# A change to a kernel

A Trainium2 kernel in raw Bass. Each change is traced through the code before it is run; then its result is given, and at the end why.

## The inputs

From the reference program:

~~~python
D_MODEL = 1024
BATCH = 1
SEQ = 512
DEPTH = 2
GRID_W = 64
CTX_LEN = 256
N_MIXERS = 3
RW_HEAD = 64
RW_HEADS = D_MODEL // RW_HEAD
RW_DECAY_LORA = 64
RW_AAA_LORA = 64
RW_GATE_LORA = 128
AT_HEAD = 128
AT_Q_HEADS = D_MODEL // AT_HEAD
AT_KV_HEADS = 2
Q_BLOCK = 128
ROPE_BASE = 10000.0
NA_HEAD = 64
NA_HEADS = D_MODEL // NA_HEAD
WIN_H = 8
WIN_W = 16
D_FF = -(-8 * D_MODEL // (3 * 256)) * 256
N_RWKV = len(range(0, DEPTH, N_MIXERS))
N_GQA = len(range(1, DEPTH, N_MIXERS))
N_NA = len(range(2, DEPTH, N_MIXERS))
RMS_EPS = 1e-6
LNX_EPS = 64e-5
NORM_EPS = 1e-12
kernel_name = "hybrid_rwkv7_gqa_natten_prefix_dit"
~~~

The reference program's inputs, by name, type and shape:

~~~text
x: float32 [1, 512, 1024]
c: float32 [1, 1024]
ctx: float32 [1, 256, 1024]
c_ctx: float32 [1024]
mod_w: float32 [2, 1024, 6144]
mod_b: float32 [2, 6144]
norm_mix: float32 [2, 1024]
norm_ffn: float32 [2, 1024]
ff_w1: float32 [2, 1024, 2816]
ff_w3: float32 [2, 1024, 2816]
ff_w2: float32 [2, 2816, 1024]
rw_mu: float32 [1, 6, 1024]
rw_wr: float32 [1, 1024, 1024]
rw_wk: float32 [1, 1024, 1024]
rw_wv: float32 [1, 1024, 1024]
rw_wo: float32 [1, 1024, 1024]
rw_w0: float32 [1, 2, 1024]
rw_w1: float32 [1, 2, 1024, 64]
rw_w2: float32 [1, 2, 64, 1024]
rw_a0: float32 [1, 2, 1024]
rw_a1: float32 [1, 2, 1024, 64]
rw_a2: float32 [1, 2, 64, 1024]
rw_g1: float32 [1, 1024, 128]
rw_g2: float32 [1, 128, 1024]
rw_kk: float32 [1, 1024]
rw_ka: float32 [1, 1024]
rw_rk: float32 [1, 16, 64]
rw_lnx_g: float32 [1, 1024]
rw_lnx_b: float32 [1, 1024]
at_wq: float32 [1, 1024, 1024]
at_wk: float32 [1, 1024, 256]
at_wv: float32 [1, 1024, 256]
at_wo: float32 [1, 1024, 1024]
at_gq: float32 [1, 128]
at_gk: float32 [1, 128]
na_wqkv: float32 [0, 1024, 3072]
na_wo: float32 [0, 1024, 1024]
na_gq: float32 [0, 64]
na_gk: float32 [0, 64]
na_rpb: float32 [0, 16, 15, 31]
~~~

## The kernel

This version passes the check below. Parts that the changes do not touch are left out, as marked.

~~~python
import collections
from contextlib import ExitStack
import numpy as np
import concourse.bass as bass
from concourse import mybir
F32 = mybir.dt.float32
F32R = mybir.dt.float32r
ALU = mybir.AluOpType
ACT = mybir.ActivationFunctionType
AX = mybir.AxisListType.X
P = 128
D = 1024
CT = D // P
CTX, LAT = 256, 512
TOK = CTX + LAT
SEGS = ((0, CTX), (CTX, LAT))
HALF_TOK = TOK // 2
PAD = TOK + 1
PAD_BLOCKS = ((0, HALF_TOK + 2), (HALF_TOK + 1, HALF_TOK))
# ... lines 20 to 23 left out
NCH = TOK // CH
# ... lines 25 to 28 left out
PMODB, PC, PGQ, PGK = 0, 96, 112, 113
PMU = 114
# ... lines 31 to 34 left out
PKEEP, PHALF = PC, PC + CT
# ... lines 36 to 39 left out
        self.eng, self.sem, self.off, self.n, self.outer = eng, sem, 0, 0, []
# ... lines 41 to 51 left out
def signal(eng, ins, sem, value):
    ins.then_inc(sem, 1)
    eng.wait_ge(sem, value)
def need(eng, sem, n):
    if not isinstance(n, int) or n > 0:
        eng.wait_ge(sem, n)
# ... lines 58 to 65 left out
class Core:
# ... lines 67 to 69 left out
    def sb(self, name, shape):
        return self.ctx.enter_context(self.nc.sbuf_tensor(name, shape, F32))
    def sem(self, name):
        return self.ctx.enter_context(self.nc.semaphore(name))
# ... lines 74 to 81 left out
MOD_EARLY = 8
MOD_SHARE = 14
MOD_ROWS = 32
MOD_DEEP, MOD_PARTS = 2, 2
class Modulation:
    def __init__(self, c, ctx, d, name, deep, batches, parts, before=None):
# ... lines 88 to 92 left out
        self.loaded, (self.product, self.copied, self.turned, self.stored) = c.mod_loaded, c.mod_sems
# ... lines 94 to 110 left out
    def load(self, sp, n, i):
        piece = self.parts * (n - self.first) + i
        need(sp, self.product, self.done_pieces + piece - self.deep + 1)
        l, at = n // (MOD_BLOCKS // 2), n % (MOD_BLOCKS // 2) * MOD_W
        sp.dma_start(self.raw[piece % self.deep][:], self.src[l][:, self.tiles * i:self.tiles * (i + 1), at:at + MOD_W])\
            .then_inc(self.loaded[piece % self.deep], 16)
    def multiply(self, pe, n):
# ... lines 118 to 121 left out
        at = 2 * (MOD_SHARE - 1 - slot)
        for i in range(self.parts):
# ... lines 124 to 126 left out
            for j in range(self.tiles):
                k = self.tiles * i + j
                column = 32 * (k % 4)
# ... lines 130 to 140 left out
    def copy(self, act, batch):
        act.wait_ge(self.product, self.done_pieces + self.parts * (sum(self.batches[batch]) - self.first))
        need(act, self.turned, self.done_batches + batch)
        self.nc.scalar.copy(self.row[:], self.bank(batch)[:, 0:MOD_W]).then_inc(self.copied, 1)
    def store(self, dve, batch):
# ... lines 146 to 149 left out
        mod = by_block(c.mod[:].rearrange("p l m r -> p (l m) r")[:, 2 * first:2 * (first + count), :])
        turned = self.bank(batch)[:, MOD_W:MOD_W + 2 * MOD_ROWS].rearrange("p (q n r) -> p n q r", q=2, r=2)[:, 0:count]
        bias = c.par[:, PMODB + 2 * first:PMODB + 2 * (first + count)].unsqueeze(2).to_broadcast([P, 2 * count, 2])
        self.nc.vector.tensor_tensor(mod, turned, by_block(bias), ALU.add).then_inc(self.stored, 1)
    def gain(self, dve, l, kind, base, r):
# ... lines 155 to 161 stand in the diff
    with ExitStack() as ctx:
        sb = lambda n, s: ctx.enter_context(nc.sbuf_tensor(n, s, F32))
        sem = c.passing
# ... lines 165 to 168 left out
        mods = Modulation(c, ctx, d, "mod0", 8, ((0, MOD_EARLY),), 2)
        rows_loaded, first_loaded = [sem(f"par_loaded{n}") for n in range(3)], sem("ident_loaded")
        x_loaded = [sem("ctx_loaded"), sem("x_loaded")]
        rows_turned, rows_copied, consts, gated, less = (sem(n) for n in (
            "par_turned", "par_copied", "constants", "cond_silu", "less_made"))
        squared, rooted, inverted = (sem(n) for n in ("x_squared", "x_rooted", "x_inverted"))
# ... lines 175 to 182 stand in the diff
             row_of(d["c_ctx"]), d["at_gq"], d["at_gk"]],
# ... lines 184 to 187 left out
            + [d[n].rearrange("a (m p) -> (a m) p", p=P) for n in ("rw_lnx_g", "rw_lnx_b")],
# ... lines 189 to 195 stand in the diff
            at = 0
# ... lines 197 to 199 left out
        with nc.Block() as block:
            @block.sync
            def _(sp):
# ... lines 203 to 205 left out
                sp.dma_start(xt[:, 2:T, :], d["x"][0].rearrange("(t p) e -> p t e", p=P)).then_inc(x_loaded[1], 16)
# ... lines 207 to 209 left out
                for n in range(MOD_EARLY):
# ... lines 211 to 219 stand in the diff
            def _(pe):
# ... lines 221 to 249 left out
                turn_rows(1, c.bank[7])
# ... lines 251 to 266 stand in the diff
            def _(dve):
                v = nc.vector
                def copy_rows(n, at, bank, order):
                    dve.wait_ge(rows_turned, order)
                    v.tensor_copy(c.par[:, at:at + sizes[n]], bank[:, 0:sizes[n]]).then_inc(rows_copied, 1)
                v.memset(c.cond[:], 0.0).then_inc(consts, 1)
                v.memset(c.ones[:], 1.0).then_inc(consts, 1)
                v.memset(c.eps[:, 0:1], 1e-6).then_inc(consts, 1)
                v.memset(c.eps[:, 1:2], 64e-5).then_inc(consts, 1)
                for at in (0, CTX + 1, PAD + 1):
                    v.memset(a[:, :, at:at + 1], 0.0).then_inc(consts, 1)
                copy_rows(0, 0, c.bank[0], 1)
                dve.wait_ge(first_loaded, 16)
                v.tensor_reduce(c.fold[:], c.ident[:].rearrange("p (j m) -> p m j", m=MOD_ROWS), AX, ALU.add)\
                    .then_inc(consts, 1)
# ... lines 282 to 294 left out
                v.tensor_scalar(c.par[:, PLESS:PLESS + CT], c.par[:, PKA:PKA + CT], -1.0, 1.0, ALU.mult, ALU.add).then_inc(less, 1)
                dve.wait_ge(gated, 1)
# ... lines 297 to 328 stand in the diff
                act.wait_ge(rows_copied, 1)
                nc.scalar.activation(c.cond[:, :, 2 * MOD_SHARE - 2:2 * MOD_SHARE].rearrange("p k r -> p r k"),
                                     c.par[:, PC:PC + 16].rearrange("p (r k) -> p r k", k=CT), ACT.Silu).then_inc(gated, 1)
# ... lines 332 to 335 left out
                act.wait_ge(squared, T)
                nc.scalar.activation(std[:], squares[:], ACT.Sqrt, scale=1.0 / D, bias=c.eps[:, 0:1]).then_inc(rooted, 1)
# ... lines 338 to 352 stand in the diff
    LATENT, CONTEXT = 4, 5
# ... lines 354 to 378 left out
    def sums(self, pe):
# ... lines 380 to 406 left out
    def scale(self, dve, k):
# ... lines 408 to 410 left out
        for at, n in self.segs:
# ... lines 412 to 415 left out
    def shift(self, k, at):
        return self.c.mod[:, self.layer, 24 * self.kind + k, (1 if at == 0 else 0):(2 if at == 0 else 1)]
    def high(self, act, k):
        for q, (at, n) in enumerate(self.segs):
# ... lines 420 to 423 left out
        for q, (at, n) in enumerate(self.segs):
# ... lines 425 to 431 left out
        self.at, self.width, self.segs, self.sums, self.spread = at, width, segs, sums, spread
        self.cols = slice(at, at + width)
        self.blocks = range(at // P, (at + width) // P)
class HalvedNorm:
    def __init__(self, c, ctx, name, h, layer, kind, hi, lo, halves, plain=None):
        sem = lambda n: ctx.enter_context(c.nc.semaphore(f"{name}_{n}"))
# ... lines 438 to 444 left out
        self.normed, self.rounded, self.plain_made, self.rest = (each(n) for n in ("normed", "rounded", "plain", "rest"))
# ... lines 446 to 464 left out
    def sums(self, pe, b):
# ... lines 466 to 493 left out
    def scale(self, dve, k, b):
# ... lines 495 to 502 left out
        for at, n, r in side.segs:
# ... lines 504 to 507 left out
    def shift(self, k, r):
        return self.c.mod[:, self.layer, 24 * self.kind + k, r:r + 1]
    def high(self, act, k, b):
        act.wait_ge(self.normed[b], k + 1)
        for at, n, r in self.halves[b].segs:
# ... lines 513 to 520 left out
        for at, n, r in self.halves[b].segs:
# ... lines 522 to 556 left out
class SplitWeights:
# ... lines 558 to 561 left out
        self.loaded, (self.rounded, self.rest, self.product) = c.weight_sems[0:2], c.weight_sems[2:5]
        self.at, self.loads = c.weight_units, c.weight_loads
        c.weight_units, c.weight_loads = c.weight_units + units, [c.weight_loads[s] + loads[s] for s in range(2)]
    def free(self, sp, n):
        need(sp, self.rest, self.at + n - 1)
    def load(self, sp, n, s, src):
        self.free(sp, n)
        sp.dma_start(self.raw[s][:, 0:src.shape[1], :], src).then_inc(self.loaded[s], 16)
# ... lines 570 to 574 left out
    def subtract(self, eng, n, s, k_tiles):
        eng.wait_ge(self.rounded, self.at + n + 1)
        signal(eng, eng.tensor_tensor(self.lo[s][:, 0:k_tiles, :], self.raw[s][:, 0:k_tiles, :],
                                                 self.hi[s][:, 0:k_tiles, :].bitcast(F32), ALU.subtract), self.rest,
               self.at + n + 1)
# ... lines 580 to 587 left out
        mm = pe.matmul(out, a, b, start=(first and n == 0), stop=(last and n == 2), skip_group_check=onto)
    return mm
def rwkv_inputs(c, d, a, xx, pre, mix_lo0, w_raw, hidden, full, dram, mods_before):
    nc = c.nc
    with ExitStack() as ctx:
        sb = lambda n, s, dt=F32: ctx.enter_context(nc.sbuf_tensor(n, s, dt))
        done_before, sem = c.leave(), c.passing
        UNITS = 3 * CT
        HALF_K = CT // 2
# ... lines 597 to 605 stand in the diff
        mods = Modulation(c, ctx, d, "mod1", MOD_DEEP, batches, MOD_PARTS, mods_before)
        gains = sem("norm_gains")
# ... lines 608 to 612 left out
        shifted, mixed, mix_rounded, mix_rest = (sem(n) for n in ("shifted", "mixed", "mix_rounded", "mix_rest"))
# ... lines 614 to 618 left out
        evac_lat, evac_ctx, kept = sem("proj_lat_copied"), sem("proj_ctx_copied"), sem("rkv_stored")
# ... lines 620 to 632 left out
        def mods_of(n):
            count, steps = MOD_BLOCKS - MOD_EARLY, CT * (UNITS - 1)
            places = [(2 * b + 1) * steps // (2 * count) for b in range(count)]
            return [(MOD_EARLY + b, at % CT) for b, at in enumerate(places) if at // CT == n]
        def mixed_large(q, k):
# ... lines 638 to 651 stand in the diff
                def load_low(m):
                    need(sp, low_rest, CT * m)
# ... lines 654 to 657 left out
                        sp.dma_start(low_raw[:], small[m]).then_inc(low_loaded, 16)
                def load_mods(n):
# ... lines 660 to 666 stand in the diff
                    m, i = n // CT, n % CT
                    load(2 * n + 3)
# ... lines 669 to 672 left out
                    if n == UNITS - 1:
                        sp.wait_ge(mix_rest, UNITS)
                        sp.wait_ge(low_mix_rest, UNITS)
                        sp.wait_ge(kept, 16 * 2 * CT)
# ... lines 677 to 682 left out
                    sp.dma_start(dram[m][:, i, :], out(n)).then_inc(kept, 16)
                sp.wait_ge(kept, 16 * UNITS)
            @block.tensor
            def _(pe):
# ... lines 687 to 697 left out
                def mod(b):
# ... lines 699 to 713 stand in the diff
                                              (w_hi[part % 3][:, j, :], w_lo[part % 3][:, j, :]),
                                              (mix_hi[m % 2][:, k, at:at + width], mix_lo[m % 2][:, k, at:at + width]),
                                              k == 0, k == CT - 1)
                        if j == HALF_K - 1:
                            mm.then_inc(w_product, 1)
# ... lines 719 to 726 left out
            def _(dve):
# ... lines 728 to 738 stand in the diff
                    v.tensor_scalar(x[:, 0:CTX:CTX - 1], x[:, 0:CTX:CTX - 1], of[:, k, 1:2], None, ALU.add)
                    return v.tensor_scalar(x[:, CTX + 1:PAD:LAT - 1], x[:, CTX + 1:PAD:LAT - 1], of[:, k, 0:1], None, ALU.add)
                def fill(k):
                    for r, cols in SIDES:
                        ins = v.tensor_scalar(pre[:, k, cols], pre[:, k, cols], c.gain[:, 0, 0, r, k:k + 1],
                                              c.mod[:, 0, k, r:r + 1], ALU.mult, ALU.add)
                    signal(dve, ins, filled, k // 2 + 1)
                def first_edges(k):
                    if k % 2:
                        dve.wait_ge(filled_odd, k // 2 + 1)
                    at_edges(pre[:, k, :], first_edge, k).then_inc(mixed, 1)
# ... lines 750 to 752 left out
                def mix(out_, mu, k, done):
                    signal(dve, v.scalar_tensor_tensor(out_, xx[:, k, :], c.par[:, PMU + 8 * mu + k:PMU + 8 * mu + k + 1],
                                                       a[:, k, 1:PAD + 1], ALU.mult, ALU.add), mixed, done)
# ... lines 756 to 763 stand in the diff
                def rest_low(n, nth, step):
# ... lines 765 to 771 left out
                    signal(dve, v.tensor_tensor(low_mix_lo[:], full[1][:], low_mix_hi[:].bitcast(F32), ALU.subtract),
                           low_mix_rest, step + 1)
# ... lines 774 to 797 stand in the diff
                    if n < CT:
                        shift(n + 1)
# ... lines 800 to 807 left out
                    if m < 2 and not low_steps(n):
                        rest_large(m + 1, i)
                    for b, _ in mods_of(n):
# ... lines 811 to 817 stand in the diff
                dve.wait_ge(mods.stored, mods.done_batches + len(batches))
                for l in range(2):
                    for kind, base in ((0, PNM), (1, PNF)):
                        for r in range(2):
                            if l or kind:
                                mods.gain(v, l, kind, base, r).then_inc(gains, 1)
            @block.gpsimd
            def _(pool):
                nc.clear_and_free_semaphores(done_before)
            @block.scalar
# ... lines 828 to 840 stand in the diff
                    m, k = step // CT, step % CT
# ... lines 842 to 844 left out
                    act.wait_ge(mixed, mixed_low(n, nth) + 1)
                    need(act, low_product, step)
                    signal(act, nc.scalar.copy(low_mix_hi[:], full[1][:]), mix_rounded, mixed_low(n, nth) + 1)
                def fill(k):
                    for r, cols in SIDES:
                        ins = nc.scalar.activation(pre[:, k, cols], pre[:, k, cols], ACT.Identity, scale=c.gain[:, 0, 0, r, k:k + 1],
                                                   bias=c.mod[:, 0, k, r:r + 1])
                    ins.then_inc(filled_odd, 1)
# ... lines 853 to 859 stand in the diff
                        ins = nc.scalar.activation(a[:, k, cols], a[:, k, cols], ACT.Identity, scale=c.gain[:, 0, 0, r, k:k + 1],
                                                   bias=c.mod[:, 0, k, r:r + 1])
                    ins.then_inc(modulated, 1)
                def finish_low(m):
                    act.wait_ge(low_product, CT * (m + 1))
                    if m == 2:
                        act.wait_ge(kept, 16 * (UNITS - 2))
                    f = (ACT.Tanh, ACT.Copy, ACT.Sigmoid)[m]
                    for b, src, dst, width in PAD_PIECES:
# ... lines 869 to 883 stand in the diff
                    m, i = n // CT, n % CT
                    round_weights(2 * n + 2)
# ... lines 886 to 891 left out
                    for b, _ in mods_of(n):
# ... lines 893 to 899 stand in the diff
                    signal(act, ins, evac_ctx, n + 1)
                    if n in (CT, 2 * CT, UNITS - 1):
# ... lines 902 to 923 left out
def recurrence(c, d, dram, hidden, full):
    nc = c.nc
    with ExitStack() as ctx:
        sb = lambda n, s: ctx.enter_context(nc.sbuf_tensor(n, s, F32))
        done_before, sem = c.leave(), c.passing
# ... lines 929 to 945 left out
        keep = sb("keep", [P, TOK])
# ... lines 947 to 955 left out
        state, kept = [sb(f"state{q}", [P, 2, CH]) for q in range(2)], sb("state_kept", [P, 2, CH])
# ... lines 957 to 973 left out
        before = lambda e: ep[0][:, :, 0:CH] if e == 0 else ep[1][:, :, 1:]
        through = lambda e: ep[0][:, :, 1:] if e == 0 else ep[1][:, :, 0:CH]
# ... lines 976 to 1389 left out
        with nc.Block() as block:
            @block.sync
            def _(sp):
# ... lines 1393 to 1395 left out
                def load(t):
# ... lines 1397 to 1992 left out
        sem = lambda n: ctx.enter_context(c.nc.semaphore(f"{name}_{n}"))
# ... lines 1994 to 1998 left out
        self.rounded, self.rest, self.product = sem("weights_rounded"), sem("weights_rest"), sem("product")
# ... lines 2000 to 2004 left out
        self.w_hi, self.w_lo = ([sb(f"{n}{s}", F32R) for s in range(4)] for n in ("hi", "lo"))
# ... lines 2006 to 2078 left out
        bank, side = (2 * (m % 2) + b if m < 4 else 4 * b + m - 4), self.norm.halves[b]
        for at, n, r in side.segs:
# ... lines 2081 to 2085 left out
        def subtract(n):
            dve.wait_ge(self.rounded, n + 1)
            self.nc.vector.tensor_tensor(self.w_lo[n % 4][:], self.raw[n % 2][:], self.w_hi[n % 4][:].bitcast(F32), ALU.subtract)\
                .then_inc(self.rest, 1)
# ... lines 2090 to 2114 left out
            def _(sp):
                def pair(i):
                    for s in range(2):
                        cols = slice(s * P, s * P + P) if isinstance(i, int) else bass.ds((2 * i + s) * P, P)
                        if not isinstance(i, int):
                            w.load(sp, 2 * i + s, s, view[:, :, cols])
                by_two(sp, 0, CT // 2, pair)
            @block.tensor
            def _(pe):
                def pair(i):
                    for s in range(2):
                        n = 2 * i + s
                        pe.wait_ge(w.rest, w.at + n + 1)
                        need(pe, added, ns * (n - 1))
                        for k in range(CT):
                            for q, (at, width) in enumerate(blocks):
                                mm = three_passes(pe, c.bank[2 * s + q][:, 0:width], (w.hi[s][:, k, :], w.lo[s][:, k, :]),
                                                  (hi[:, k, at:at + width], lo[:, k, at:at + width]),
                                                  k == 0, k == CT - 1)
                        mm.then_inc(w.product, 1)
                by_two(pe, 0, CT // 2, pair)
            @block.scalar
            def _(act):
                def pair(i):
                    for s in range(2):
                        w.round(act, 2 * i + s, s, i, CT)
                        if not isinstance(i, int):
                            act.wait_ge(added, ns * (2 * i + s - 1))
                            norm.square(act, 2 * i + s - 2, s)
                by_two(act, 0, CT // 2, pair)
                norm.table(act)
            @block.gpsimd
            def _(pool):
                norm.clear(pool)
                with pool.Fori(1, CT // 2) as i:
                    for s in range(2):
                        norm.accumulate(pool, 2 * i + s - 2, s)
# ... lines 2152 to 2169 left out
def feed_forward(c, d, h, hi, lo, layer, segs, norm, following=None):
# ... lines 2171 to 2175 left out
    UP, UNITS = 2 * HT, 2 * HT + CT
# ... lines 2177 to 2179 left out
        sem = lambda n: ctx.enter_context(nc.semaphore(f"{name}_{n}"))
# ... lines 2181 to 2198 left out
            def _(sp):
                def tile(half, m, parity):
                    col = (half * HT + m) * P
                    cols = slice(col, col + P) if isinstance(m, int) else bass.ds(col, P)
                    for s in range(2):
                        w.load(sp, UNITS * half + 2 * m + s, s, up[s][:, :, cols])
                def outputs(half, j):
                    for s in range(2):
                        col = (2 * j + s) * P
                        cols = slice(col, col + P) if isinstance(j, int) else bass.ds(col, P)
                        w.load(sp, UNITS * half + UP + 2 * j + s, s, down[:, half * HT:(half + 1) * HT, cols])
                halves(sp, tile, outputs)
# ... lines 2211 to 2293 left out
            def _(pool):
                for s in range(2):
                    w.subtract(pool, s, s, CT)
                if following:
                    pool.wait_ge(norm.summed, norm.number + 1)
                    following.clear(pool)
                    with pool.Fori(1, CT // 2) as j:
                        for s in range(2):
                            following.accumulate(pool, 2 * j + s - 2, s)
            @block.vector
            def _(dve):
                def multiply(half, m, parity):
                    t = HT * half + m
                    dve.wait_ge(w.product, w.at + UNITS * half + 2 * m + 2)
                    dve.wait_ge(activated, t + 1)
                    for q, (at, width) in enumerate(blocks):
                        g = slice(at - at0, at - at0 + width)
                        ins = nc.vector.tensor_tensor(prod[:, g], c.bank[4 * parity + 2 + q][:, 0:width], silu[:, g], ALU.mult)
                    signal(dve, ins, multiplied, t + 1)
                    dve.wait_ge(g_rounded, t + 1)
                    at = bass.ds(m, 1) if not isinstance(m, int) else slice(m, m + 1)
                    flat = lambda g: g[:, at, :].rearrange("p o t -> p (o t)")
                    signal(dve, nc.vector.tensor_tensor(flat(g_lo), prod[:], flat(g_hi).bitcast(F32), ALU.subtract),
                           g_rest, t + 1)
# ... lines 2318 to 2353 left out
SLOTS = 4
PAIRS = FT // 2
HALF_K = CT // 2
# ... lines 2357 to 2366 left out
        self.total, self.at = {}, {}
# ... lines 2368 to 2374 left out
def feed_forward_seven(c, ctx, place, d, h, hi, lo, norm, before, following):
# ... lines 2376 to 2399 left out
    sem = lambda n: ctx.enter_context(nc.semaphore(f"ffn0_{n}"))
    sb = lambda n, s, dt=F32: place.enter_context(nc.sbuf_tensor(f"ffn0_{n}", s, dt))
    raw = [sb(f"raw{s}", [P, CT * 2 * P]) for s in range(2)]
    w_hi = [sb(f"w_hi{s}", [P, HALF_K, P], F32R) for s in range(SLOTS)]
# ... lines 2404 to 2406 left out
    with nc.sbuf_tensor("ffn0_operand", [P, CT, TOK], F32) as y:
# ... lines 2408 to 2414 left out
    sums = sb("sums", [P, 4, HALF_K, P])
# ... lines 2416 to 2419 left out
    summed, rounded, rest, product = (sem(n) for n in ("weight_sums", "weight_rounded", "weight_rest", "products"))
# ... lines 2421 to 2446 left out
        row, at = {"B11": (0, 0), "B12": (0, H), "B21": (1, 0), "B22": (1, H),
                   "T1": (0, 0), "T3": (0, H), "T4": (1, 0), "T2": (1, H)}[name]
# ... lines 2449 to 2556 left out
        part = PARTS - 1
# ... lines 2558 to 2583 left out
    class Part:
# ... lines 2585 to 2591 left out
        load = sum = round = low = normalize = plain_first = plain = silu = multiply = nothing
# ... lines 2593 to 2597 left out
    def sync(sp):
        class Sp(Part):
            def load(self, item):
# ... lines 2601 to 2617 left out
    def tensor(pe):
        class Pe(Part):
# ... lines 2620 to 2629 left out
                self.freed[self.use.at[("bank",) + key]] = (sem_of, n)
# ... lines 2631 to 2660 left out
            def multiply(self, unit, q):
                if unit == 1:
                    self.frees((1, q), dve_done, self.of("dve", 1, q))
                elif q == 0:
                    self.frees((unit, "P1"), dve_done, self.of("dve", unit, 0))
# ... lines 2666 to 2778 left out
    def vector(dve):
        v = nc.vector
        class Dve(Part):
# ... lines 2782 to 2822 left out
            def multiply(self, unit, q):
# ... lines 2824 to 2883 left out
    sem = lambda n: ctx.enter_context(nc.semaphore(n))
# ... lines 2885 to 2986 left out
        for part in (first, second):
# ... lines 2988 to 3015 left out
        for n, part in enumerate((first, second)):
# ... lines 3017 to 3060 left out
def attend(c, q, k, v, o_hi, o_lo, following, raw):
    nc = c.nc
    QT = LAT // P
    T = TOK // P
# ... lines 3065 to 3068 left out
    with ExitStack() as ctx:
        sb = lambda n, s: ctx.enter_context(nc.sbuf_tensor(n, s, F32))
        sem = lambda n: ctx.enter_context(nc.semaphore(n))
# ... lines 3072 to 3081 left out
        with nc.Block() as block:
            @block.sync
            def _(sp):
                for s in range(2):
                    sp.dma_start(raw[s][:], following[:, :, s * P:(s + 1) * P]).then_inc(c.weight_sems[s], 16)
# ... lines 3087 to 3133 left out
                def copy(n):
                    h, at = n // QT, n % QT * P
                    act.wait_ge(turned, n + 1)
                    need(act, out_ready, h - 1)
                    signal(act, nc.scalar.copy(pt[h % 2][:, :, at:at + P].rearrange("p (b s) t -> p b s t", b=2),
                                               c.banks[:, 4:6, 0:HALF].rearrange("p b (s t) -> p b s t", t=P)), copied, n + 1)
# ... lines 3140 to 3153 left out
            def _(dve):
# ... lines 3155 to 3161 left out
                def scale(n):
# ... lines 3163 to 3179 left out
def store(c, h, out):
    nc = c.nc
    T = LAT // P
    with ExitStack() as ctx:
# ... lines 3184 to 3186 left out
        with nc.Block() as block:
            @block.tensor
            def _(pe):
                for t in range(T):
                    for q in range(2):
                        n = 2 * t + q
                        if n >= 4:
                            pe.wait_ge(copied, n - 3)
                        for k in range(4):
                            mm = pe.transpose(c.bank[n % 4][:, k * P:(k + 1) * P],
                                              h[:, 4 * q + k, CTX + t * P:CTX + (t + 1) * P], c.ident[:])
                        mm.then_inc(turned, 1)
            @block.vector
            def _(dve):
                for n in range(2 * T):
                    dve.wait_ge(turned, n + 1)
                    nc.vector.tensor_copy(y[:, n // 2, 512 * (n % 2):512 * (n % 2) + 512], c.bank[n % 4][:])\
                        .then_inc(copied, 1)
            @block.sync
            def _(sp):
                for t in range(T):
                    sp.wait_ge(copied, 2 * t + 2)
                    sp.dma_start(rows[t], y[:, t, :]).then_inc(stored, 16)
                sp.wait_ge(stored, 16 * T)
def backbone(nc, d, out):
    with ExitStack() as ctx:
        c = Core(nc, ctx)
        c.banks = ctx.enter_context(nc.psum_tensor("banks", [P, 8, 512], F32))
        c.bank = [c.banks[:, n, :] for n in range(8)]
# ... lines 3216 to 3218 left out
        c.par, c.mod, c.gain = c.sb("par", [P, NPAR]), c.sb("mod", [P, 2, 48, 2]), c.sb("gain", [P, 2, 2, 2, CT])
        c.cond, c.eps = c.sb("cond", [P, CT, 2 * MOD_SHARE - 2 + MOD_ROWS]), c.sb("eps", [P, 2])
# ... lines 3221 to 3226 stand in the diff
        c.norms, c.norm_steps = 0, 0
        c.norm_sems = [c.sem(f"norm_{n}") for n in (
            "squared", "pooled", "summed", "rooted", "inverted", "spread", "normed", "rounded", "rest")]
        c.weight_sems = [c.sem(f"weights_{n}") for n in ("loaded0", "loaded1", "rounded", "rest", "product")]
        c.weight_units, c.weight_loads = 0, [0, 0]
        wide = lambda n, dt=F32: nc.sbuf_tensor(n, [P, CT, TOK], dt)
        with nc.sbuf_tensor("hidden", [P, 3, TOK], F32) as hidden, nc.sbuf_tensor("mix_full0", [P, PAD], F32) as full0, \
                nc.sbuf_tensor("mix_full1", [P, PAD], F32) as full1:
            full = (full0, full1)
            with nc.sbuf_tensor("shifted", [P, CT, PAD], F32) as xx, nc.sbuf_tensor("normed", [P, CT, PAD + 2], F32) as a, \
                    ExitStack() as ctx:
                with nc.sbuf_tensor("mix_unshifted", [P, CT, PAD], F32) as pre:
                    pass
                mix_lo0 = ctx.enter_context(nc.sbuf_tensor("mix_lo0", [P, CT, PAD], F32R))
                proj_raw = [ctx.enter_context(nc.sbuf_tensor(f"proj_raw{s}", [P, CT // 2, P], F32)) for s in range(3)]
                mods = opening(c, d, a, xx, pre, proj_raw, spill)
# ... lines 3243 to 3246 left out
        with wide("operand_hi", F32R) as hi, wide("operand_lo", F32R) as lo, ExitStack() as ctx:
# ... lines 3248 to 3256 left out
            with nc.sbuf_tensor("q_heads", [P, HEADS, LAT], F32) as q, nc.sbuf_tensor("k_heads", [P, KV_HEADS, TOK], F32) as k, \
                    nc.sbuf_tensor("v_rows", [P, TOK // P, KV_HEADS * P], F32) as v:
# ... lines 3259 to 3262 left out
                        def _(sp):
                            out_proj.sync(sp)
                            ffn.sync(sp)
                            proj.sync(sp, ffn.up_done)
                        @block.tensor
                        def _(pe):
                            out_proj.tensor(pe)
                            ffn.tensor(pe)
                            proj.tensor(pe)
                        @block.scalar
                        def _(act):
                            first_round, ffn_scalar = ffn.scalar(act, proj.first_round)
                            out_proj.scalar(act, first_round)
                            ffn_scalar()
                            proj.scalar(act)
                        @block.gpsimd
                        def _(pool):
                            nc.clear_and_free_semaphores(c.leave())
                            out_proj.gpsimd(pool, ffn.first_low)
                            ffn.gpsimd(pool, proj.first_low)
                            proj.gpsimd(pool)
                        @block.vector
                        def _(dve):
                            out_proj.vector(dve)
                            last_add = ffn.vector(dve)
                            proj.vector(dve, last_add)
# ... lines 3289 to 3297 left out
def shape_tables():
# ... lines 3299 to 3308 left out
    keep = np.broadcast_to(np.arange(TOK) % CH != 0, (P, TOK)).astype(f)
# ... lines 3310 to 3338 left out
~~~

## The check

Each version is built for the chip and then run in the instruction-level simulator with its race detector on. The run must end, and the outputs must be finite and agree with the reference within bounds. A version can fail by a data race, a semaphore race, a deadlock, NaN or inf, wrong values, a read of memory that it has not written, or a refusal by the build. The simulator fills memory that was never written with NaN and refuses most reads of bytes that still belong to an earlier tile.

## Change 1, to the kernel above

~~~diff
--- before.py
+++ after.py
@@ -155,7 +155,6 @@
         c = self.c
         return dve.scalar_tensor_tensor(c.gain[:, l, kind, r, :], c.mod[:, l, 24 * kind + 8:24 * kind + 16, r], 1.0,
                                         c.par[:, base + 8 * l:base + 8 * l + 8], ALU.add, ALU.mult)
-KEPT = 4
 def opening(c, d, a, xx, pre, first_weights, spilled):
     nc = c.nc
     T = TOK // P
@@ -175,8 +174,7 @@
         scaled = [sem(f"x_was_scaled{n}") for n in range(2)]
         turned, raw_copied = sem("tokens_turned"), sem("x_channels_copied")
         s_turned, xs_copied, gains = sem("xs_turned"), sem("xs_copied"), sem("norm0_gains")
-        first_sum, sums, differed, kept, premixed = (sem(n) for n in (
-            "first_neighbours", "neighbours", "neighbour_difference", "own_part", "mixed_unshifted"))
+        sums, kept, premixed = (sem(n) for n in ("neighbours", "own_part", "mixed_unshifted"))
         row_of = lambda x: x.rearrange("(m p) -> m p", p=P)
         lists = [
             [d["mod_b"].rearrange("l (m p) -> (l m) p", p=P), d["c"].rearrange("b (m p) -> (b m) p", p=P),
@@ -189,7 +187,7 @@
             [d[n].rearrange("a (m p) -> (a m) p", p=P) for n in ("norm_mix", "norm_ffn")],
         ]
         sizes = [114, 120, 32]
-        OWN = (range(0, 3), range(3, T))
+        OWN = (range(0, 4), range(4, T))
         lat_bank = lambda k: c.bank[(4 + k) % 6]
         scaled_bank = lambda k: c.bank[4 - 2 * (k % 3):6 - 2 * (k % 3)]
         def rows_load(eng, n):
@@ -211,9 +209,9 @@
                     for i in range(2):
                         mods.load(sp, n, i)
                 wr = d["rw_wr"][0].rearrange("(k p) e -> p k e", p=P)
-                for part in range(2):
-                    sp.dma_start(first_weights[part][:], wr[:, CT // 2 * part:CT // 2 * (part + 1), 0:P])\
-                        .then_inc(c.weight_sems[part], 16)
+                for part in range(3):
+                    n, k = part // 2, CT // 2 * (part % 2)
+                    sp.dma_start(first_weights[part][:], wr[:, k:k + CT // 2, n * P:n * P + P]).then_inc(c.first_weights[part], 16)
                 sp.wait_ge(raw_copied, 4 + CT)
                 sp.dma_start(spilled, h[:]).then_inc(c.spilled, 16)
             @block.tensor
@@ -251,16 +249,13 @@
                 turn_rows(2, c.bank[6])
                 pe.wait_ge(gated, 1)
                 pe.wait_ge(rows_copied, 3)
-                mods.multiply(pe, 0)
-                mods.multiply(pe, 1)
                 pe.wait_ge(raw_copied, 4 + CT)
                 for n in range(2):
                     pe.wait_ge(scaled[n], len(OWN[n]))
                 for k in range(CT):
                     turn_scaled(k)
-                    if k % 2:
-                        mods.multiply(pe, 2 + k // 2)
-                mods.multiply(pe, 6)
+                    if k:
+                        mods.multiply(pe, k - 1)
                 mods.multiply(pe, 7)
                 mods.turn(pe, 0)
             @block.vector
@@ -297,32 +292,17 @@
                 first = c.par[:, PMU:PMU + CT]
                 v.tensor_scalar(c.par[:, PKEEP:PKEEP + CT], first, -1.0, 1.0, ALU.mult, ALU.add).then_inc(less, 1)
                 signal(dve, v.tensor_scalar(c.par[:, PHALF:PHALF + CT], first, 0.5, None, ALU.mult), less, 3)
+                dve.wait_ge(consts, 8)
                 for k in range(CT):
-                    if k == 0:
-                        dve.wait_ge(consts, 8)
-                        dve.wait_ge(xs_copied, 1)
-                        signal(dve, v.tensor_tensor(xx[:, 0, :], a[:, 0, 0:PAD], a[:, 0, 2:PAD + 2], ALU.add), first_sum, 1)
-                    else:
-                        dve.wait_ge(sums, k)
-                    if k < KEPT:
-                        signal(dve, v.scalar_tensor_tensor(xx[:, k, :], xx[:, k, :], 0.5, a[:, k, 1:PAD + 1], ALU.mult,
-                                                           ALU.subtract), differed, k + 1)
-                        own, factor = a[:, k, 1:PAD + 1], PMU
-                    else:
-                        dve.wait_ge(kept, k - KEPT + 1)
-                        own, factor = pre[:, k, :], PHALF
-                    v.scalar_tensor_tensor(pre[:, k, :], xx[:, k, :], c.par[:, factor + k:factor + k + 1], own,
+                    dve.wait_ge(xs_copied, k + 1)
+                    signal(dve, v.tensor_tensor(xx[:, k, :], a[:, k, 0:PAD], a[:, k, 2:PAD + 2], ALU.add), sums, k + 1)
+                    dve.wait_ge(kept, k + 1)
+                    v.scalar_tensor_tensor(pre[:, k, :], xx[:, k, :], c.par[:, PHALF + k:PHALF + k + 1], pre[:, k, :],
                                            ALU.mult, ALU.add).then_inc(premixed, 1)
                 mods.store(dve, 0)
                 dve.wait_ge(mods.stored, 1)
                 for r in range(2):
                     mods.gain(v, 0, 0, PNM, r).then_inc(gains, 1)
-            @block.gpsimd
-            def _(pool):
-                pool.wait_ge(consts, 8)
-                for k in range(1, CT):
-                    pool.wait_ge(xs_copied, k + 1)
-                    nc.gpsimd.tensor_tensor(xx[:, k, :], a[:, k, 0:PAD], a[:, k, 2:PAD + 2], ALU.add).then_inc(sums, 1)
             @block.scalar
             def _(act):
                 act.wait_ge(consts, 8)
@@ -338,15 +318,19 @@
                 act.wait_ge(inverted, 1)
                 for t in OWN[1]:
                     nc.scalar.activation(xs[:, t, :], xt[:, t, :], ACT.Identity, scale=std[:, t:t + 1]).then_inc(scaled[1], 1)
+                def keep(k):
+                    if k == 0:
+                        act.wait_ge(less, 3)
+                    act.wait_ge(xs_copied, k + 1)
+                    nc.scalar.activation(pre[:, k, :], a[:, k, 1:PAD + 1], ACT.Identity, scale=c.par[:, PKEEP + k:PKEEP + k + 1])\
+                        .then_inc(kept, 1)
                 for k in range(CT):
                     act.wait_ge(s_turned, k + 1)
                     nc.scalar.copy(a[:, k, 1:CTX + 1], scaled_bank(k)[0][:, 0:CTX])
                     nc.scalar.copy(a[:, k, CTX + 2:TOK + 2], scaled_bank(k)[1][:, 0:LAT]).then_inc(xs_copied, 1)
-                act.wait_ge(less, 3)
-                act.wait_ge(xs_copied, CT)
-                for k in range(KEPT, CT):
-                    nc.scalar.activation(pre[:, k, :], a[:, k, 1:PAD + 1], ACT.Identity, scale=c.par[:, PKEEP + k:PKEEP + k + 1])\
-                        .then_inc(kept, 1)
+                    if k:
+                        keep(k - 1)
+                keep(CT - 1)
                 mods.copy(act, 0)
         return mods
 class Norm:
@@ -597,9 +581,7 @@
         mix_hi1, mix_lo1 = sb("mix_hi1", [P, CT, PAD], F32R), sb("mix_lo1", [P, CT, PAD], F32R)
         w_hi = [sb(f"proj_hi{s}", [P, HALF_K, P], F32R) for s in range(3)]
         w_lo = [sb(f"proj_lo{s}", [P, HALF_K, P], F32R) for s in range(3)]
-        w_loaded, (w_rounded, w_rest, w_product) = [*c.weight_sems[0:2], sem("proj_loaded2")], c.weight_sems[2:5]
-        w_at, w_loads = c.weight_units, [*c.weight_loads, 0]
-        c.weight_units, c.weight_loads = c.weight_units + 2 * UNITS, [n + 2 * UNITS // 3 for n in c.weight_loads]
+        w_loaded, (w_rounded, w_rest, w_product) = c.first_weights, (sem(f"proj_{n}") for n in ("rounded", "rest", "product"))
         low_raw = sb("low_rank_raw", [P, CT, P])
         low_hi, low_lo = sb("low_rank_hi", [P, 2, P], F32R), sb("low_rank_lo", [P, 2, P], F32R)
         batches = [(n, min(MOD_SHARE, MOD_BLOCKS - n)) for n in range(MOD_EARLY, MOD_BLOCKS, MOD_SHARE)]
@@ -638,14 +620,19 @@
             return CT * q + k + sum(len(low_steps(n)) for n in range(CT * (q - 1) + k)) if q else k
         def mixed_low(n, nth):
             return CT + min(n + 1, 2 * CT) + sum(len(low_steps(u)) for u in range(n)) + nth
-        def column(t, k):
-            return t[:, k, :]
+        def split(part):
+            return part - 1
+        def used(part):
+            return HALF_K * (part + 1) if part < 2 else part + 7
         with nc.Block() as block:
             @block.sync
             def _(sp):
                 def load(part):
                     if part < 2 * UNITS:
-                        need(sp, w_rest, w_at + part - 2 if part > 2 else 0)
+                        if part < 5:
+                            sp.wait_ge(w_product, used(part - 3))
+                        else:
+                            sp.wait_ge(w_rest, split(part - 3))
                         n, k = part // 2, HALF_K * (part % 2)
                         tile = n % CT
                         sp.dma_start(w_raw[part % 3][:], large[n // CT][:, k:k + HALF_K, tile * P:tile * P + P])                            .then_inc(w_loaded[part % 3], 16)
@@ -660,7 +647,6 @@
                     for b, _ in mods_of(n) if n < UNITS else []:
                         for i in range(MOD_PARTS):
                             mods.load(sp, b, i)
-                load(2)
                 load_low(0)
                 load_mods(0)
                 for n in range(UNITS):
@@ -699,15 +685,29 @@
                     mods.multiply(pe, b)
                     if mods.opens(b) and b > MOD_EARLY:
                         mods.turn(pe, mods.batch_of(b) - 1)
-                for n in range(UNITS):
+                def first_unit():
+                    for k in range(CT):
+                        part, j = k // HALF_K, k % HALF_K
+                        if j == 0:
+                            pe.wait_ge(w_loaded[part], 16)
+                        pe.wait_ge(mixed, k + 1)
+                        for b, (at, width) in enumerate(PAD_BLOCKS):
+                            mm = pe.matmul(c.bank[b][:, 0:width], w_raw[part][:, j, :], pre[:, k, at:at + width],
+                                           start=(k == 0), stop=(k == CT - 1))
+                        mm.then_inc(w_product, 1)
+                        for b, at in mods_of(0):
+                            if at == k:
+                                mod(b)
+                first_unit()
+                for n in range(1, UNITS):
                     m, i, s = n // CT, n % CT, n % 2
                     need(pe, evac_lat, n - 1)
                     need(pe, evac_ctx, n - 1)
                     for k in range(CT):
                         part, j = 2 * n + k // HALF_K, k % HALF_K
                         if j == 0:
-                            pe.wait_ge(w_rest, w_at + part + 1)
-                        if i == 0:
+                            pe.wait_ge(w_rest, split(part))
+                        if i == 0 or n == 1:
                             pe.wait_ge(mix_rest, CT * m + k + 1)
                         for b, (at, width) in enumerate(PAD_BLOCKS):
                             mm = three_passes(pe, c.bank[2 * s + b][:, 0:width],
@@ -728,11 +728,11 @@
                 v = nc.vector
                 def subtract(part):
                     if part < 2 * UNITS:
-                        dve.wait_ge(w_rounded, w_at + part + 1)
+                        dve.wait_ge(w_rounded, split(part))
                         signal(dve, v.tensor_tensor(w_lo[part % 3][:], w_raw[part % 3][:], w_hi[part % 3][:].bitcast(F32),
-                                                    ALU.subtract), w_rest, w_at + part + 1)
+                                                    ALU.subtract), w_rest, split(part))
                 def shift(k):
-                    if KEPT <= k < CT:
+                    if k < CT:
                         v.scalar_tensor_tensor(xx[:, k, :], xx[:, k, :], 0.5, a[:, k, 1:PAD + 1], ALU.mult, ALU.subtract)\
                             .then_inc(shifted, 1)
                 def at_edges(x, of, k):
@@ -756,8 +756,10 @@
                 def mix_large(q, k):
                     mix(full[0][:], MU_LARGE[q], k, mixed_large(q, k) + 1)
                 def rest_large(q, k):
-                    if q and k == 0:
-                        need(dve, w_product, w_at + 2 * CT * (q - 1) if q > 1 else 0)
+                    if q == 0:
+                        dve.wait_ge(w_product, k + 1)
+                    elif q > 1 and k == 0:
+                        dve.wait_ge(w_product, used(2 * CT * (q - 1) - 1))
                     dve.wait_ge(mix_rounded, mixed_large(q, k) + 1)
                     signal(dve, v.tensor_tensor(mix_lo[q % 2][:, k, :], full[0][:] if q else pre[:, k, :],
                                                 mix_hi[q % 2][:, k, :].bitcast(F32), ALU.subtract), mix_rest, CT * q + k + 1)
@@ -774,24 +776,15 @@
                 signal(dve, v.tensor_scalar(edge[:], c.mod[:, 0, 0:CT, :], -0.5, None, ALU.mult), edges_made, 1)
                 signal(dve, v.tensor_tensor(first_edge[:], edge[:], c.par[:, PMU:PMU + CT].unsqueeze(2).to_broadcast([P, CT, 2]),
                                             ALU.mult), edges_made, 2)
-                fill(0)
-                first_edges(0)
-                fill(2)
-                first_edges(1)
-                first_edges(2)
-                rest_large(0, 0)
-                subtract(0)
-                rest_large(0, 1)
-                for k in range(2, CT, 2):
-                    if k + 2 < CT:
-                        fill(k + 2)
-                    first_edges(k + 1)
-                    if k + 2 < CT:
-                        first_edges(k + 2)
+                for k in range(0, CT, 2):
+                    fill(k)
+                    first_edges(k)
+                    if k:
+                        first_edges(k - 1)
+                first_edges(CT - 1)
+                shift(0)
+                for k in range(CT):
                     rest_large(0, k)
-                    if k == 2:
-                        subtract(1)
-                    rest_large(0, k + 1)
                 for n in range(UNITS):
                     m, i = n // CT, n % CT
                     subtract(2 * n + 2)
@@ -811,7 +804,7 @@
                         if mods.opens(b) and b > MOD_EARLY:
                             mods.store(dve, mods.batch_of(b) - 1)
                     subtract(2 * n + 3)
-                    dve.wait_ge(w_product, w_at + 2 * n + 2)
+                    dve.wait_ge(w_product, used(2 * n + 1))
                     need(dve, kept, 16 * (n - 1))
                     signal(dve, v.tensor_copy(out(n)[:, HALF_TOK:TOK], c.bank[2 * (n % 2) + 1][:, 0:HALF_TOK]), evac_lat, n + 1)
                 mods.store(dve, len(batches) - 1)
@@ -828,13 +821,14 @@
             def _(act):
                 def round_weights(part):
                     if part < 2 * UNITS:
-                        act.wait_ge(w_loaded[part % 3], 16 * (w_loads[part % 3] + part // 3 + 1))
-                        need(act, w_product, w_at + part - 2 if part > 2 else 0)
-                        signal(act, nc.scalar.copy(w_hi[part % 3][:], w_raw[part % 3][:]), w_rounded, w_at + part + 1)
+                        act.wait_ge(w_loaded[part % 3], 16 * (part // 3 + 1))
+                        if part > 4:
+                            act.wait_ge(w_product, used(part - 3))
+                        signal(act, nc.scalar.copy(w_hi[part % 3][:], w_raw[part % 3][:]), w_rounded, split(part))
                 def round_large(q, k):
                     act.wait_ge(mixed, mixed_large(q, k) + 1)
                     if q > 1 and k == 0:
-                        act.wait_ge(w_product, w_at + 2 * CT * (q - 1))
+                        act.wait_ge(w_product, used(2 * CT * (q - 1) - 1))
                     signal(act, nc.scalar.copy(mix_hi[q % 2][:, k, :], full[0][:] if q else pre[:, k, :]), mix_rounded,
                            mixed_large(q, k) + 1)
                 def round_low(n, nth, step):
@@ -853,7 +847,7 @@
                 def modulate(k):
                     if k >= CT:
                         return
-                    need(act, shifted, k - KEPT + 1)
+                    act.wait_ge(shifted, k + 1)
                     for r, cols in SIDES:
                         nc.scalar.activation(xx[:, k, cols], xx[:, k, cols], ACT.Identity, scale=c.gain[:, 0, 0, r, k:k + 1])
                     for r, cols in ((1, slice(1, CTX + 1)), (0, slice(CTX + 2, PAD + 1))):
@@ -869,15 +863,14 @@
                         nc.scalar.activation(hidden[:, m, dst:dst + width], c.bank[4 + b][:, src:src + width], f)\
                             .then_inc(small_copied, 1)
                 fill(1)
-                round_weights(0)
+                fill(3)
                 round_large(0, 0)
+                fill(5)
                 round_large(0, 1)
-                for k in range(2, CT, 2):
-                    fill(k + 1)
-                    if k == 2:
-                        round_weights(1)
+                round_large(0, 2)
+                fill(7)
+                for k in range(3, CT):
                     round_large(0, k)
-                    round_large(0, k + 1)
                 modulate(0)
                 act.wait_ge(c.spilled, 16)
                 for n in range(UNITS):
@@ -893,7 +886,7 @@
                         if mods.closes(b):
                             mods.copy(act, mods.batch_of(b))
                     round_weights(2 * n + 3)
-                    act.wait_ge(w_product, w_at + 2 * n + 2)
+                    act.wait_ge(w_product, used(2 * n + 1))
                     need(act, kept, 16 * (n - 1))
                     for b, src, dst, width in PAD_PIECES[0:2]:
                         ins = nc.scalar.copy(out(n)[:, dst:dst + width], c.bank[2 * (n % 2)][:, src:src + width])
@@ -3221,6 +3214,7 @@
         rkv_dram = [nc.dram_tensor(n, [P, CT, TOK], F32, kind="Internal").ap() for n in ("r_all", "k_all", "v_all", "mixed_all")]
         spill = nc.dram_tensor("residual", [P, CT, TOK], F32, kind="Internal").ap()
         latent = SEGS[1:]
+        c.first_weights = [c.sem(f"proj_loaded{s}") for s in range(3)]
         c.spilled, c.first_loaded = c.sem("tokens_spilled"), c.sem("first_pair_loaded")
         c.mod_loaded = [c.sem(f"mod_loaded{s}") for s in range(8)]
         c.mod_sems = [c.sem(f"mod_{n}") for n in ("product", "row_copied", "turned", "stored")]
~~~

### Trace

1. The hunks, in order.
 - `KEPT` goes.
 - Opening semaphores `first_sum` and `differed` go.
 - `OWN` becomes 0..3 and 4..5.
 - Sync loads three weight parts on `c.first_weights[0..2]`.
 - PE interleaves `mods.multiply(k - 1)` with `turn_scaled(k)`.
 - DVE makes every neighbour sum `xx[:, k]` and every `pre[:, k]`. The gpsimd block goes. ACT `keep(k)` writes `pre[:, k]`.
 - `rwkv_inputs`: own rounded/rest/product semaphores; `split`, `used`; new waits in `load`; PE `first_unit` reads `w_raw` and `pre` directly into banks 0 and 1.
 - DVE: `shift` for all k, a new wait in `rest_large`, and the prologue of fills and `first_edges` rewritten.
 - ACT: new thresholds, and the prologue of `fill` and `round_large` rewritten.
 - Backbone creates `c.first_weights`.

2. Opening, scaling and modulation. With T = 6, the waits `scaled[n] >= len(OWN[n])` become 4 and 2. The ACT loop runs over `OWN[1]`, giving 2 increments. The DVE loop is left out. PE multiplies 0..6 for k = 1..7, then 7: all eight. `gated` and `rows_copied` 3 are still waited on before them. This closes.

3. Opening sums. Does DVE see the zero pads and the copies? `consts` reaches 4 (cond, ones, two eps), plus 3 pads, plus 1 fold = 8, and DVE waits for 8. For k = 0 it waits for `xs_copied` 1, writes `xx[:, 0, :]` with a signal, waits for `kept` 1, and then multiplies by PHALF onto `pre[:, 0]`. For k = 7 both thresholds are 8. ACT calls `keep(k-1)` after copy k and `keep(7)` last, so `kept` reaches 8.
 PKEEP and PHALF cover columns 96..111. They are written before `less` reaches 3, and `keep(0)` waits for 3. DVE overwrites those columns only after `gated`. The removed Pool waits (`consts` 8, `xs_copied`) have DVE counterparts. Nothing printed before `less` 3 on DVE waits on `xs_copied`, so no cycle shows.

4. Weight slots. Part 2 in opening is n = 1, k = 0, columns 128..255, into `proj_raw2`: matching part 2 of unit 1. `first_unit` increments `w_product` once per k, reaching 8; `used(0)=4`, `used(1)=8`, `used(2)=9`, `used(3)=10`.
 Load of part 3 into slot 0 waits for 4, part 4 into slot 1 for 8, and part 5 for `w_rest` 1, which is part 2's subtraction. Rounding part 5 waits for 9, when PE has finished `w_hi[2]` of part 2. Loaded thresholds are 16 for part 2, 32 for part 3, and 16·16 = 256 for part 47. Each later load is gated on consumption of the earlier one, so increments do not overlap on a slot semaphore.

5. Do later users of `c.weight_sems` break? `c.weight_units` and `weight_loads` now stay 0, and nothing in these two functions increments those semaphores. `SplitWeights` with `at = 0` therefore counts from zero; `free` for n = 0 and 1 has nonpositive thresholds and skips. Consistent in the printed lines.

6. `pre` and `mix_lo0`. The tensor `mix_unshifted` is released by its `pass` and `mix_lo0`, of the same shape and element size, is allocated next, so they appear to be the same bytes. `rest_large(0, k)` then writes over `pre[:, k]`. Could it overtake PE's new direct read? It waits for `w_product` k + 1, which the last matmul of that k gives. It also waits for the rounding. This closes: k = 0 on 1, k = 7 on 8. Unit 1 waits for `mix_rest` k + 1 because of `n == 1`.

7. Which event does PE's `pe.wait_ge(mixed, k + 1)` name? It should mean that `pre[:, k]` has its fill and its edge correction. `first_edges(k)` ends in `.then_inc(mixed, 1)` without regard to k, so meaning depends on DVE's issue order. The old order was edges 0, 1, 2, 3, 4, ... : ascending.
 The new loop is `fill(k)`, `first_edges(k)`, `if k: first_edges(k - 1)`:
 - k = 0: edges 0, `mixed` = 1.
 - k = 2: edges 2, `mixed` = 2; edges 1, `mixed` = 3.
 - k = 4: edges 4, `mixed` = 4; edges 3, `mixed` = 5.
 - k = 6: edges 6, `mixed` = 6; edges 5, `mixed` = 7.
 - After: edges 7, `mixed` = 8.
 So `mixed >= 2` says rows 0 and 2, not row 1; `mixed >= 4` says 0, 2, 1, 4, not 3; `mixed >= 6` lacks row 5.

8. Is there another wait that closes row 1? PE at k = 1 has part 0, j = 1, so no weight wait; it waits for `mixed` 2 and reads `pre[:, 1, at:at + width]`, including columns 0 and 255, which `at_edges` writes on DVE. DVE has issued edges 1 at best after the increment to 2. PE also has no wait on `filled_odd`: DVE's wait `filled_odd` 1 sits inside `first_edges(1)`, after that increment. So even ACT's `fill(1)` writes to `pre[:, 1]` are unordered with PE's read.

9. ACT has the same hole. `round_large(0, 1)` waits for `mixed_large(0, 1) + 1` = 2 and copies `pre[:, 1, :]` to `mix_hi`, while edges 1 on DVE may still be pending. Its own `fill(1)` precedes it, but DVE's edge write does not. The same holds for rows 3 and 5 at thresholds 4 and 6. Row 2 at threshold 3 and row 7 at threshold 8 are covered. The Trainium skill's architecture overview says engines are ordered only through semaphores, so issue timing closes nothing here.

10. Remaining places. `modulate(0)` waits for `shifted` 1 from `shift(0)`, and `shift(n + 1)` follows in the loop up to 8. `rest_large(0, k)` needs PE and ACT progress; of DVE's work both need only the earlier edges, so no cycle appears. fp32 matmul operands into PSUM banks of at most 386 columns fit 512.

11. Ranking. The count of `mixed` is posted by one engine in a fixed order, so this is no semaphore race but a count that guards the wrong row. The unordered read and write of `pre` rows 1, 3 and 5 exist on every schedule, and a race detector should report them before any output is compared; wrong edge values would be the consequence. The forecast is a data race, in `first_unit` or `round_large(0, 1)`.

Verdict before the run: it fails with a data race (chance of passing: 4 in 100).

### Result

The version failed with a data race.

~~~text
RaceCondition: Single-core race (core 0)
READ(mix_unshifted) without proper synchronization with prior op WRITE(mix_unshifted) which is Activation instruction #36, but this READ is only synchronized with Activation instructions through #35.
Prior Instruction I-3352 : ACT Activation out=[dt.float32@mix_unshifted_set+769:[[6152, 128], [1, 257]]] in=[dt.float32@mix_unshifted_set+769:[[6152, 128], [1, 257]], dt.float32@mod_set+3:[[192, 128], [1, 1]], dt.float32@gain_set+9:[[64, 128], [1, 1]], 0] func=ActivationFunctionType.Identity 
Current Instruction I-829 :  PE Matmult wait:S[mixed]>=2 out=[dt.float32@banks_set:[[4096, 128], [1, 386]]] in=[dt.float32@mix_unshifted_set+769:[[6152, 128], [1, 386]], dt.float32@proj_raw0_set+128:[[512, 128], [1, 128]]] start_tensor_calc=False stop_tensor_calc=False tile_size=(128, 128) tile_position=(0, 0) 
~~~

## Trying a fix

Step 7 found it, with step 8 for this pair: the message's PE read at offset 769 is `pre[:, 1]`, guarded by `mixed` 2, and I-3352 is ACT's `fill(1)`. Posting edges in ascending order restores every threshold, including step 9's, for PE and ACT together.

~~~diff
--- before.py
+++ after.py
@@ -779,7 +779,7 @@
                 for k in range(0, CT, 2):
                     fill(k)
-                    first_edges(k)
                     if k:
                         first_edges(k - 1)
+                    first_edges(k)
                 first_edges(CT - 1)
                 shift(0)
~~~

Edges now run 0 to 7, so `mixed` k + 1 names rows up to k, and odd rows carry the `filled_odd` wait. No cycle arises: ACT issues `fill(1)` and `fill(3)` before waiting for `mixed` 1, `fill(5)` before 2 and `fill(7)` after 3. Counts and space are unchanged. The remaining risk is a later fault in the new weight waits or in left-out users of the weight semaphores, hidden until now by this early stop. Chance of passing: 86 in 100.

The patched version passed the check.

The run confirms, in the simulator with its race detector, that ascending edges leave no reported race and that no other fault which this check reports lay behind it; the patched version was not run on a chip. The patch cures the fault and keeps the rest of the change. It gives up only the early place of the edges of rows 2, 4 and 6 on DVE. Thresholds per row at PE's and ACT's waits (3, 5 and 7 for rows 1, 3 and 5) would be another place to mend; that was not run.

## Why change 1 failed

A count says only how many increments have come; which row it stands for is fixed by the order in which DVE issues `first_edges`. That rule comes from the code and the message. The Trainium skill's architecture overview says engines synchronise only through semaphores, so a chip could also read row 1 uncorrected (not run). In the passing kernel the edges were issued in ascending order, and PE's projections read only `mix_hi` and `mix_lo`, behind `mix_rest`.

The trace in hindsight. The forecast was right and for the right cause. Step 7 decided it by listing `mixed` after each edge, and step 8 named both unordered writers. The message confirms one of them, `fill(1)`; it does not name the row 1 edges.

Step 2 rests on the left-out DVE scaling loop, and step 6 infers the shared bytes of `mix_unshifted` and `mix_lo0` from allocation order.

The second hole, `round_large(0, 1)` in step 9, has the same root, and the patched version lacks it. The pass of the patched version also settles, in the simulator, the doubts closed in steps 3, 4, 5 and 10.

To carry over. When a change reorders a loop whose increments share one counting semaphore, or adds a reader that waits for k + 1, list which row each increment stands for and compare it with the row each waiter reads.
